# A change to a kernel

A Trainium2 kernel in Tile. Each change is traced through the code before it is run; then its result is given, and at the end why.

## The inputs

From the reference program:

~~~python
D_MODEL = 1024
BATCH = 1
SEQ = 256
DEPTH = 2
CHUNK = 64
SSD_HEAD_DIM = 64
SSD_WIDTH = D_MODEL // 2
SSD_HEADS = SSD_WIDTH // SSD_HEAD_DIM
SSD_GROUPS = 2
SSD_HPG = SSD_HEADS // SSD_GROUPS
SSD_STATE = 64
SSD_CONV = 4
SSD_XBC = SSD_WIDTH + 2 * SSD_GROUPS * SSD_STATE
RWKV_HEAD_DIM = 64
RWKV_WIDTH = D_MODEL // 4
RWKV_HEADS = RWKV_WIDTH // RWKV_HEAD_DIM
RWKV_DECAY_RANK = 32
RWKV_ICLR_RANK = 32
RWKV_GATE_RANK = 64
RWKV_SPLITS = [RWKV_WIDTH, RWKV_WIDTH, RWKV_WIDTH, RWKV_DECAY_RANK, RWKV_ICLR_RANK, RWKV_GATE_RANK]
RWKV_IN = sum(RWKV_SPLITS)
RWKV_GN_EPS = 64e-5
GLA_VALUE_DIM = 64
GLA_WIDTH = D_MODEL // 4
GLA_HEADS = GLA_WIDTH // GLA_VALUE_DIM
GLA_KEY_DIM = GLA_VALUE_DIM // 2
GLA_QK_WIDTH = GLA_HEADS * GLA_KEY_DIM
GLA_GATE_RANK = 16
GLA_GATE_TEMP = 16.0
MIX_WIDTH = SSD_WIDTH + RWKV_WIDTH + GLA_WIDTH
IN_SPLITS = [SSD_WIDTH, SSD_XBC, SSD_HEADS, RWKV_IN, GLA_QK_WIDTH, GLA_QK_WIDTH, GLA_WIDTH, GLA_WIDTH, GLA_GATE_RANK]
N_GROUPS = 4
~~~

The reference program's inputs, by name, type and shape:

~~~text
x: float32 [1, 256, 1024]
ln_in_g: float32 [1024]
ln_in_b: float32 [1024]
w_in: float32 [2, 1024, 2968]
ssd_conv_w: float32 [2, 4, 768]
ssd_conv_b: float32 [2, 768]
ssd_dt_bias: float32 [2, 8]
ssd_a_log: float32 [2, 8]
ssd_d: float32 [2, 8]
ssd_norm_g: float32 [2, 512]
rwkv_mu: float32 [2, 896]
rwkv_w0: float32 [2, 256]
rwkv_w2: float32 [2, 32, 256]
rwkv_a0: float32 [2, 256]
rwkv_a2: float32 [2, 32, 256]
rwkv_g2: float32 [2, 64, 256]
rwkv_k_k: float32 [2, 256]
rwkv_k_a: float32 [2, 256]
rwkv_r_k: float32 [2, 4, 64]
rwkv_ln_g: float32 [2, 256]
rwkv_ln_b: float32 [2, 256]
gla_w_a2: float32 [2, 16, 128]
gla_b_a: float32 [2, 128]
gla_norm_g: float32 [2, 256]
w_out: float32 [2, 1024, 1024]
ln1_g: float32 [2, 1024]
ln1_b: float32 [2, 1024]
moe_w_rg: float32 [2, 1024, 4]
moe_b_rg: float32 [2, 4]
moe_w_re: float32 [2, 1024, 32]
moe_b_re: float32 [2, 32]
moe_w_gate: float32 [2, 32, 1024, 512]
moe_w_up: float32 [2, 32, 1024, 512]
moe_w_down: float32 [2, 32, 512, 1024]
ln2_g: float32 [2, 1024]
ln2_b: float32 [2, 1024]
~~~

## The kernel

This version passes the check below. Parts that the changes do not touch are left out, as marked.

~~~python
import math
from contextlib import ExitStack, nullcontext
import concourse.bass as bass
import concourse.tile as tile
from concourse import mybir
from concourse.bass import ds
from concourse._compat import with_exitstack
F32 = mybir.dt.float32
F32R = mybir.dt.float32r
I32 = mybir.dt.int32
AF = mybir.ActivationFunctionType
OP = mybir.AluOpType
AX = mybir.AxisListType
L, T, D = 2, 256, 1024
N_IN = 2968
NE, FF = 32, 512
CAP = 32
QE = 4
NR = 5
NX = 3
NH = 10
PB = dict(r=3, d=3, s=2)
WB = dict(x=1, r=27, d=9, s=7, sh=4)
PRI = ("r", "side", "s", "g", "d")
LS = 2
GO = 0
CAP_R = 2.5
KW = 0.7
DL = 4
NA = 3
GR = 2
KINDS = ("R", "R", "X", "X", "R", "rrrr", "rrrr", "rrrr", "R", "rrrd", "H", "H", "R", "H", "H", "H", "ddds",
         "X", "rrrr", "rrrr", "rrrr")
ISSUE = 17
HH = 2
CN = 1
ZT = "r"
ZZ = "r"
COLS = dict(r=(1288, 256), v=(1800, 256), bc=(1024, 256), x0=(512, 256), x1=(768, 256), gg=(2696, 256), z0=(0, 256),
            z1=(256, 256), gk=(2312, 128), gv=(2440, 256))
ORDER = ("r", "v", "bc", "x0", "x1", "gk", "gv", "gg", "z0", "z1")
OUTS = (0, 1, 2, 3)
RS0 = 2
RES = 1
PR = 0
XG = (0, 1, 2)
LX = 1
WE = 1
SP = 2
FIRST = "lrq"
FT = "ddds"
FRONT = 1
SMB = 1
LNEXP = "natural_log_exp_and_others"
SUBV = 2
SV = 4
QO = (1, 0, 0, 1)
ALPHA = math.sqrt(2.0)
CDEC = math.exp(-0.5)
PP = {}
_o = 0
for _n, _c in [("cw", 24), ("cb", 6), ("sng", 4), ("mu", 7), ("w0", 2), ("a0", 2), ("kk", 2),
               ("ka", 2), ("rk", 2), ("lng", 2), ("lnb", 2), ("ba", 1), ("gng", 2), ("D", 4),
               ("g1", 8), ("b1", 8), ("gx", 8), ("bx", 8)]:
    PP[_n] = _o
    _o += _c
NPP = _o
CC = {}
_o = 0
for _n, _c in [("ident", 128), ("eps", 6), ("sel", 8), ("ones", 128), ("strict", 128), ("blk", 128),
               ("iota", 64), ("big", 72), ("sel16", 8)]:
    CC[_n] = _o
    _o += _c
NCC = _o
for _n, _c in [("m384", 384), ("neg", 128), ("lev", 192), ("half", 2), ("cen", 128), ("rmask", 128), ("pad", 62)]:
    CC[_n] = _o
    _o += _c
NCM = _o
NC0 = 142
@with_exitstack
def hybrid_trunk(ctx, tc, x, w_in, w_sm, pp, sw, rows, w_r, lnv, cst, w_out,
                 w_gate, w_up, w_down, out, dbg=None, stages=None):
    nc = tc.nc
    const = ctx.enter_context(tc.tile_pool(name="const", bufs=1))
    ring = ctx.enter_context(tc.tile_pool(name="ring", bufs=NR))
    hring = ctx.enter_context(tc.tile_pool(name="hring", bufs=NH))
    wk = ctx.enter_context(tc.tile_pool(name="wk", bufs=1))
    sm = ctx.enter_context(tc.tile_pool(name="sm", bufs=SMB))
    psp = ctx.enter_context(tc.tile_pool(name="psp", bufs=8, space=bass.MemoryType.PSUM))
    def shaped(t, shape):
        n = 1
        for s in shape:
            n *= s
        v = t[:, 0:n]
        if len(shape) == 2:
            v = v.rearrange("p (a b) -> p a b", a=shape[0])
        elif len(shape) == 3:
            v = v.rearrange("p (a b c) -> p a b c", a=shape[0], b=shape[1])
        elif len(shape) == 4:
            v = v.rearrange("p (a b c d) -> p a b c d", a=shape[0], b=shape[1], c=shape[2])
        return v
    cur = ["x"]
    def ps(*shape, tag=None):
        t = tag or cur[0]
        t = "r" if t == "x" else t
        return shaped(psp.tile([128, 512], F32, tag="ps_" + t, name="ps", bufs=PB[t]), shape)
    def w512(*shape, name="w", tag=None):
        t = tag or cur[0]
        return shaped(wk.tile([128, 512], F32, tag="w_" + t, name=name, bufs=WB[t]), shape)
    def w256(*shape, name="w", tag=None):
        t = (tag or cur[0]) + "h"
        return shaped(wk.tile([128, 264], F32, tag="w_" + t, name=name, bufs=WB[t]), shape)
    def wide(name):
        return ring.tile([128, 2048], F32, tag="xs", name=name, bufs=NX)
    def quarters_of(v):
        return [[v[:, (2 * t + n) * 512:(2 * t + n + 1) * 512] for n in range(2)] for t in range(2)]
    def quarters(name, tag=None):
        return [[w512(512, name=name, tag=tag) for n in range(2)] for t in range(2)]
    def small(n, name, bufs=None, dt=F32):
        return sm.tile([128, n], dt, tag=name, name=name, bufs=bufs)
# ... lines 121 to 123 left out
    def chain_t(i):
        if last_t[0] is not None:
            after(i, last_t[0])
        last_t[0] = i
    def act(out, in_, func, **kw):
        i = nc.scalar.activation(out, in_, func, **kw)
        if func in tabs:
            chain_t(i)
        return i
    def tables(name):
        chain_t(nc.scalar.preload_act_table_set(name))
    def after(a, b):
        tc.add_manual_dep(a.ins, b.ins.name, mybir.DependencyInfo(mybir.DependencyClass.NoSync,
                                                                  mybir.DependencyReason.DATA), reason="order")
    V = nc.vector
    G = nc.gpsimd
    class Line:
        def __init__(self, eng):
            self.eng, self.last = eng, None
        def __getattr__(self, name):
            def issue(*a, **k):
                return self.put(getattr(self.eng, name)(*a, **k))
            return issue
        def put(self, i):
            if self.last is not None:
                after(i, self.last)
            self.last = i
            return i
    Q = dict(P=Line(nc.tensor), A=Line(nc.scalar), V=Line(V), G=Line(G))
    flat = lambda a: a.rearrange("p a b -> p (a b)")
    def dump(name, ap):
        if dbg and name in dbg:
            nc.sync.dma_start(out=dbg[name], in_=ap)
    def dump_h(name, h):
        if dbg and name in dbg:
            for t in range(2):
                for n in range(2):
                    nc.sync.dma_start(out=dbg[name][:, t, n * 512:(n + 1) * 512], in_=h[t][n])
    xin = quarters_of(wide("h"))
    for t in range(2):
        for n in range(2):
            nc.sync.dma_start(out=xin[t][n], in_=x[0, t * 128:(t + 1) * 128, n * 512:(n + 1) * 512])
    C = const.tile([128, NCC], F32, name="C")
    P = const.tile([128, L, NPP], F32, name="P")
    ROWS = const.tile([128, L, 52], F32, name="ROWS")
# ... lines 169 to 190 left out
    def c(name, n=None, off=0):
        o = CC[name] + off
        return C[:, o:o + n]
# ... lines 194 to 198 left out
    HS = [slice(0, 64), slice(64, 128)]
    def p_(l, name, i=0, n=1):
        o = PP[name] + i
        return P[:, l, o:o + n]
    GB = const.tile([128, L, 2, 8], F32, name="GB")
    SEL = const.tile([64, 8], F32, name="SEL")
    IDR = const.tile([128, 128], F32, name="IDR")
    half, scaled, normed, powed = {}, [None], [None], [None]
    def stats(h, t, n):
        if t not in half:
            half[t] = small(2 * 6, "bst%d" % t).rearrange("p (c s) -> p c s", c=2), set()
        half[t][1].add(n)
        i = V.bn_stats(out=half[t][0][:, n, :], in_=h[t][n])
        if t and scaled[0] is not None:
            after(i, scaled[0])
    def norm_stats(h, t):
        for n in range(2):
            if t not in half or n not in half[t][1]:
                stats(h, t, n)
        stv = half.pop(t)[0]
        mv = small(2, "bmv%d" % t)
        rs = small(3, "brs%d" % t)
        V.bn_aggr(out=mv, in_=flat(stv))
        i = V.tensor_scalar(rs[:, 0:1], mv[:, 1:2], 1e-5, None, op0=OP.add)
        scaled[0] = i
        powed[0] = G.tensor_tensor(out=rs[:, 1:2], in0=rs[:, 0:1], in1=mhalf, op=OP.pow)
        return mv[:, 0:1], rs[:, 1:2], rs[:, 2:3]
    def normalize(h, dst, t, st=None):
        mean, rstd, nm = st or norm_stats(h, t)
        i = V.scalar_tensor_tensor(nm, mean, -1.0, rstd, op0=OP.mult, op1=OP.mult)
        normed[0] = V.tensor_scalar(dst[t][0], h[t][0], mean, rstd, op0=OP.subtract, op1=OP.mult)
        if st and t == 0:
            after(i, scaled[0])
            after(normed[0], scaled[0])
        act(dst[t][1], h[t][1], AF.Identity, scale=rstd, bias=nm)
    DP = const.tile([128, L, 41], F32, name="DP")
    def setup():
        G.tensor_copy(out=IDR.bitcast(F32R), in_=ident)
        for l in range(L):
            G.tensor_scalar(DP[:, l, 0:7], p_(l, "mu", 0, 7), -1.0, 1.0, op0=OP.mult, op1=OP.add)
            G.tensor_scalar(DP[:, l, 7:11], p_(l, "w0", 0, 4), 0.5, None, op0=OP.mult)
            G.tensor_scalar(DP[:, l, 11:13], p_(l, "ka", 0, 2), 0.5, None, op0=OP.mult)
            for o, n, k in ((15, "D", 4), (19, "sng", 4), (23, "gng", 2)):
                G.tensor_scalar(DP[:, l, o:o + k], p_(l, n, 0, k), 0.5, None, op0=OP.mult)
            G.tensor_scalar(DP[:, l, 25:41], p_(l, "g1", 0, 16), ALPHA, None, op0=OP.mult)
            G.tensor_scalar(DP[:, l, 13:15], p_(l, "ka", 0, 2), -0.5, 1.0, op0=OP.mult, op1=OP.add)
    last_x = [None, None]
    rows_gb = []
    def transposed(src, h, g, b, between):
        pt = [ps(2, 256, tag="rrrs"[kq]) for kq in range(4)]
        st = [norm_stats(src, t) for t in range(2)]
        for t in range(2):
            normalize(src, h, t, st[t])
            for k in range(8):
                nc.tensor.transpose(pt[k // 2][:, k % 2, t * 128:(t + 1) * 128],
                                    h[t][k // 4][:, (k % 4) * 128:(k % 4 + 1) * 128], ident)
        o = [w512(2, 256, name="xT", tag="r") for kq in range(4)]
        hi, lo = ([v[:, kq * 512:(kq + 1) * 512].rearrange("p (a b) -> p a b", a=2) for kq in range(4)]
                  for v in (wide("xh"), wide("xl")))
        def evac(kq):
            for a in range(2):
                k = kq * 2 + a
                if kq % 2:
                    V.tensor_scalar(o[kq][:, a], pt[kq][:, a], g[:, k:k + 1], b[:, k:k + 1], op0=OP.mult, op1=OP.add)
                else:
                    act(o[kq][:, a], pt[kq][:, a], AF.Identity, scale=g[:, k:k + 1], bias=b[:, k:k + 1])
        def parts(kq):
            if kq % 2:
                last_x[kq // 2] = act(hi[kq].bitcast(F32R), o[kq], AF.Copy)
            else:
                V.tensor_copy(out=hi[kq].bitcast(F32R), in_=o[kq])
            (G if kq in XG else V).tensor_tensor(out=lo[kq].bitcast(F32R), in0=o[kq], in1=hi[kq], op=OP.subtract)
        for kq in (0, 2):
            evac(kq)
            evac(kq + 1)
            parts(kq)
            parts(kq + 1)
        between()
        return [(hi[k // 2][:, k % 2].bitcast(F32R), lo[k // 2][:, k % 2].bitcast(F32R), o[k // 2][:, k % 2]) for k in range(8)]
    def affine(h, gi):
        for n in range(2):
            for i, op in ((0, OP.mult), (1, OP.add)):
                r = w512(512, name="lnv", tag="d")
                nc.scalar.dma_start(out=r, in_=bass.AP(tensor=lnv.tensor, offset=lnv.offset + (gi + i) * D + n * 512,
                                                       ap=[[0, 128], [1, 512]]))
                for t in range(2):
                    G.tensor_tensor(out=h[t][n], in0=h[t][n], in1=r, op=op)
                yield
    def bcast_rows():
        r, w = w512(512, name="lnr", tag="s"), wide("lnv")
        for n in range(2):
            for i in range(2):
                q = 32 * (2 * n + i)
                nc.gpsimd.dma_start(out=r[q:q + 1], in_=bass.AP(
                    tensor=lnv.tensor, offset=lnv.offset + (4 * L + i) * D + n * 512, ap=[[512, 1], [1, 512]]))
        for n in range(2):
            rows_gb.append([w[:, (2 * n + i) * 512:(2 * n + i + 1) * 512] for i in range(2)])
            for i in range(2):
                q = 32 * (2 * n + i)
                p = ps(512, tag="r")
                mm(p, lhsT=ones[q:q + 1], rhs=r[q:q + 1])
                act(rows_gb[n][i], p, AF.Copy)
    def finish(h, rows):
        st = [norm_stats(h, t) for t in range(2)]
        o = quarters_of(wide("h"))
        def scaled_(t, n):
            return V.scalar_tensor_tensor(o[t][n], h[t][n], st[t][0], rows[n][0], op0=OP.subtract, op1=OP.mult)
        def store(t, n):
            (nc.scalar if QO[2 * t + n] else nc.sync).dma_start(out=out[0, t * 128:(t + 1) * 128, n * 512:(n + 1) * 512], in_=o[t][n])
        def shifted(t, n, eng):
            i = eng.scalar_tensor_tensor(o[t][n], o[t][n], st[t][1], rows[n][1], op0=OP.mult, op1=OP.add)
            store(t, n)
            return i
        mean, rstd, nm = st[0]
        i = V.scalar_tensor_tensor(nm, mean, -1.0, rstd, op0=OP.mult, op1=OP.mult)
        j = scaled_(0, 0)
        after(j, i)
        after(j, scaled[0])
        act(o[0][1], h[0][1], AF.Identity, scale=rstd, bias=nm)
        after(G.tensor_tensor(out=o[0][1], in0=o[0][1], in1=rows[1][0], op=OP.mult), powed[0])
        i = shifted(0, 0, V)
        after(scaled_(1, 1), i)
        G.tensor_tensor(out=o[0][1], in0=o[0][1], in1=rows[1][1], op=OP.add)
        store(0, 1)
        scaled_(1, 0)
        shifted(1, 1, V)
        shifted(1, 0, V)
    def slot():
        return ring.tile([128, 2048], F32, tag="w", name="wslot")
    nsub = [0]
    last = [None]
    def split(w, eng=None):
        n = w.shape[1:]
        hi = shaped(hring.tile([128, 1024], F32, tag="wh", name="whi"), n)
        i = act(hi.bitcast(F32R), w, AF.Copy)
        if last[0] is not None:
            after(i, last[0])
        last[0] = i
        nsub[0] += 1
        if eng is None:
            eng = G if nsub[0] % SUBV == 0 and nsub[0] > SV else V
        lo = shaped(hring.tile([128, 1024], F32, tag="wh", name="wlo"), n)
        i = eng.tensor_tensor(out=lo.bitcast(F32R), in0=w, in1=hi, op=OP.subtract)
        if eng is V and normed[0] is not None:
            after(i, normed[0])
        return hi.bitcast(F32R), lo.bitcast(F32R)
    def mm3(out, lhs, rhs, start, stop):
        return (mm(out, lhsT=lhs[0], rhs=rhs[0], start=start, stop=False),
                mm(out, lhsT=lhs[0], rhs=rhs[1], start=False, stop=False),
                mm(out, lhsT=lhs[1], rhs=rhs[0], start=False, stop=stop))
    def load_in(l, c0, n):
        v = slot()[:, 0:8 * n]
        nc.sync.dma_start(out=v.rearrange("p (k c) -> p k c", k=8),
                          in_=w_in[l, :, c0:c0 + n].rearrange("(k p) c -> p k c", p=128))
        return v, n
    def blocks(l):
        r = []
        for q in range(NE // QE):
            es = range(QE * q, QE * q + QE)
            r += [w[l, e, i * 512:(i + 1) * 512, :] for w in (w_gate, w_up) for i in range(2) for e in es]
            r += [w_down[l, e, i * 256:(i + 1) * 256, :] for i in range(2) for e in es]
        return r
    order = [None]
    def fetch(out, in_):
        i = nc.sync.dma_start(out=out, in_=in_)
        if order[0]:
            if order[0] is not True:
                after(i, order[0])
            order[0] = i
    def load_rows(src, kind):
        k, n = src.shape[0] // 128, src.shape[1]
        src = src.rearrange("(p k) c -> p (k c)", p=128)
        if kind in "RX":
            v = slot() if kind == "R" else wide("wwide")
            fetch(v, src)
            return [v[:, j * 512:(j + 1) * 512] for j in range(4)]
        if kind == "H":
            r = []
            for i in range(2):
                v = hring.tile([128, 1024], F32, tag="wh", name="whalf")
                fetch(v, src[:, i * 1024:(i + 1) * 1024])
                r += [v[:, 0:512], v[:, 512:1024]]
            return r
        r = []
        for j in range(4):
            v = w512(512, name="wq", tag=kind[j])
            fetch(v, src[:, j * 512:(j + 1) * 512])
            r.append(v)
        return r
    class Weights:
        def __init__(self, l):
            self.w, self.wp, self.k = {}, {}, {}
            nsub[0] = 0
            for i, (n, o, k) in enumerate([("lrq", 2056, 256), ("k", 1544, 256)] + [(n, *COLS[n]) for n in ORDER]):
                v, k = load_in(l, o, k)
                self.w[n] = v.rearrange("p (k c) -> p k c", k=8)
                constants(l, i, self.k)
            for i in OUTS:
                v = slot().rearrange("p (k c) -> p k c", k=2)
                nc.sync.dma_start(out=v, in_=w_out[l, i * 256:(i + 1) * 256, :].rearrange("(k p) c -> p k c", p=128))
                self.w[i] = v
            self.order = [(n, m) for n in self.w for m in range(1 if n == "gk" else 2)]
        def ahead(self, n, eng=None):
            while self.order and len(self.wp) < n:
                n_, m = self.order.pop(0)
                w = self.w[n_]
                self.wp[n_, m] = split(w[:, m] if isinstance(n_, int) else w[:, m * 4:(m + 1) * 4] if n_ == "gv"
                                       else w[:, :, m * 128:(m + 1) * 128], eng)
        def parts(self, nm, m):
            while (nm, m) not in self.wp:
                self.ahead(len(self.wp) + 1)
            r = self.wp.pop((nm, m))
            self.ahead(NA)
            return r
    def mixer(l, h, xT, gi, W, WR):
        clock, blocked = [0.0], set()
        class Shared(dict):
            def __setitem__(self, k, v):
                dict.__setitem__(self, k, v)
                at[k] = clock[0] + DL
                blocked.clear()
        at = {}
        sh = Shared()
        SW = W.k["sw"]
        m384, tri, neg = W.k[0][:, 0:384], W.k[0][:, 0:128], W.k[0][:, 384:512]
        cen, rmask = W.k[1][:, 194:322], W.k[1][:, 322:450]
        QD = [w512(4, 4, 32, name="QD", tag="r") for b in range(2)]
        for b in range(2):
            G.memset(QD[b], 0.0)
        def proj(nm, nm_=2):
            p = ps(2, 256)
            for m in range(nm_):
                wp = W.parts(nm, m)
                if nm == FIRST and m == 0:
                    for j, (a, b) in enumerate(((0, 0), (1, 0), (0, 1))):
                        for k in range(8):
                            mm(p[:, m, :], lhsT=wp[a][:, k], rhs=xT[k][b], start=(j + k == 0), stop=(j + k == 9))
                    yield 2.6, 0, 1
                    continue
                for k in range(8):
                    mm3(p[:, m, :], [a[:, k] for a in wp], xT[k], k == 0, k == 7)
                    if k % GR == GR - 1:
                        yield 0.33 * GR, 0, 1
            return p
        mu = lambda i: p_(l, "mu", i)
        om = lambda i: DP[:, l, i:i + 1]
        def shift(dst, p, i):
            act(dst, p, AF.Copy, scale=om(i))
            V.scalar_tensor_tensor(dst[:, 1:256], p[:, 0:255], mu(i), dst[:, 1:256], op0=OP.mult, op1=OP.add)
        q2 = lambda a: a.rearrange("p (q c) t -> p q (c t)", q=2)
        def rwkv():
# ... lines 450 to 510 left out
            AR = [w512(2, 2, 2, 64, name="AR") for g in range(2)]
# ... lines 512 to 521 left out
            yield 0.9, 4.5
            lo, hi = ([slice(o, o + 32) for o in q] for q in ((0, 64), (32, 96)))
            TM, TA, XY = (w512(2, 8, 32, name=n) for n in ("TM", "TA", "XY"))
            Tm, TT, aT, aL = TM[:, 0], TM[:, 1], TA[:, 0], TA[:, 1]
            lev = lambda s: W.k[1][:, None, 32 * s:32 * s + 32].to_broadcast([128, 8, 32])
            cbs = [(c_, b) for c_ in range(4) for b in range(2)]
            blocks_ = [(q[a], w) for q in (lo, hi) for w in range(8) for a in range(2)]
            acopy = lambda out, in_: act(out, in_, AF.Copy)
            pb = ps(2, 8, 32)
            for q in range(2):
                for w, (c_, b) in enumerate(cbs):
                    for a, hs in enumerate(HS):
                        x, y = ar(hs, b, c_, 0)[:, 32 * q:32 * q + 32], bh[hs, 4 * b + c_]
                        if q == 0:
                            mm(pb[lo[a], 1, w], lhsT=x, rhs=y[:, 0:32])
                        else:
                            mm(pb[hi[a], :, w], lhsT=x, rhs=y.rearrange("p (e t) -> p e t", e=2))
            V.tensor_tensor(out=Tm, in0=pb[:, 1], in1=lev(0), op=OP.mult)
            V.tensor_tensor(out=Tm, in0=Tm, in1=lev(5), op=OP.add)
            V.transpose(out=aT, in_=pb[:, 1])
            V.transpose(out=TT, in_=Tm)
            for a in range(2):
                acopy(aL[hi[a]], pb[hi[a], 0])
            yield 1.3, 1
            rm0 = rmask[:, 0:64]
# ... lines 547 to 550 left out
            RB = [[w512(4, 2, 64, name="RB") for a in range(2)] for b in range(2)]
            BK = [w512(4, 2, 64, name="BK") for b in range(2)]
            PV = [w512(4, 2, 64, name="PV") for b in range(2)]
            KR = [w512(4, 64, name="KR") for a in range(2)]
            AZ = [w512(2, 2, 2, 64, name="AZ") for g in range(2)]
            rm1 = rmask[:, 64:128]
            bc4 = lambda v, hs: v[hs][:, None, :].to_broadcast([hs.stop - hs.start, 4, 64])
            ALL = slice(0, 128)
            def ends(x, pos):
                for b in range(2):
                    us = slice(4 * b, 4 * b + 4)
                    G.tensor_tensor(out=BK[b][:, :, (b + pos) % 2], in0=x[:, us],
                                    in1=ecw[:, us, 63:64].to_broadcast([128, 4, 64]), op=OP.mult)
# ... lines 564 to 630 left out
            for s in range(1, 5):
                X = XY[:, s % 2]
# ... lines 633 to 643 left out
            TF = w512(4, 2, 64, name="TF")
            TC = w512(4, 2, 64, name="TC")
# ... lines 646 to 648 left out
            Y = XY[:, 1]
            p = ps(8, 32)
            for w in range(8):
                for a in range(2):
                    mm(p[lo[a], w], lhsT=aL[hi[a], w], rhs=TT[hi[a], w])
            for a in range(2):
                (V.tensor_copy, acopy)[a](out=Y[lo[a]], in_=p[lo[a]])
            yield 0.7, 0.6
            p = ps(8, 32)
            for w in range(8):
                for a in range(2):
                    mm(p[hi[a], w], lhsT=Y[lo[a], w], rhs=Tm[lo[a], w])
            for a in range(2):
                (V.tensor_copy, acopy)[a](out=tf[hi[a], :, 0:32], in_=p[hi[a]])
            yield 0.7, 0.6
            p = ps(4, 2, 64)
# ... lines 665 to 670 left out
            PQ = w512(4, 2, 64, name="PQ")
# ... lines 672 to 682 left out
            GT = w512(8, 64, name="GT")
# ... lines 684 to 698 left out
            N = w512(8, 64, name="N")
            act(N, p, AF.Copy)
            yield 1.6, 1
            S = [None, N.rearrange("p (q c) t -> p q c t", q=2)[:, :, 0, :]]
# ... lines 703 to 736 left out
        def small_proj():
            pd = ps(256)
            for k in range(8):
                g = slice(32 * (k % 4), 32 * (k % 4) + 32)
                mm(pd[g], lhsT=W.k["wsm"][:, k], rhs=xT[k][2], start=(k < 4), stop=(k >= 4))
            dga = w256(256, name="dga", tag="s")
            V.tensor_copy(out=dga, in_=pd)
            sh["dga"] = dga
            yield 0.8, 0, 1
# ... lines 746 to 758 left out
        RT = []
# ... lines 760 to 793 left out
        def prep():
# ... lines 795 to 847 left out
            Q = w256(8, 32, name="Q")
# ... lines 849 to 858 left out
        def need(*keys):
            while any(k not in sh for k in keys):
                yield None
            yield 0, max(at[k] for k in keys) - clock[0]
        def ssd():
# ... lines 864 to 866 left out
            CB = []
# ... lines 868 to 933 left out
        def linear():
# ... lines 935 to 937 left out
            KB = []
            for bg in range(3):
                t = w512(4, 128, name="KB") if bg == 0 else w512(2, 256, name="KB")
                n, nb, b0 = (128, 4, 0) if bg == 0 else (256, 2, 2 + 2 * bg)
                for i in range(nb):
                    V.tensor_scalar(t[:, i], cum[:, 1:1 + n], rb[:, b0 + i:b0 + i + 1], -60.0, op0=OP.subtract, op1=OP.max)
                act(t, t, AF.Exp, scale=-1.0)
                V.tensor_tensor(out=t, in0=t, in1=kT[:, None, 0:n].to_broadcast([128, nb, n]), op=OP.mult)
                KB += [t[:, i] for i in range(nb)]
            vg = sh["vg"]
            yield 0, 4
# ... lines 949 to 985 left out
        F = []
        def out_proj(a, n0):
# ... lines 988 to 992 left out
            wp = [W.parts(n0, m) for m in range(2)]
            hi, lo = w512(2, 256, name="yh"), w512(2, 256, name="yl")
            act(hi.bitcast(F32R), a, AF.Copy)
            V.tensor_tensor(out=lo.bitcast(F32R), in0=a, in1=hi, op=OP.subtract)
            ap = [hi.bitcast(F32R), lo.bitcast(F32R)]
            for t in range(2):
                for n in range(2):
                    p = ps(512) if i < 2 else F[t][n]
                    for m in range(2):
                        j = mm3(p, [v[:, m, t * 128:(t + 1) * 128] for v in ap],
                                [v[:, n * 512:(n + 1) * 512] for v in wp[m]], m == 0 and i < 3,
                                i != 2 and m == 1)
                        if i == 3 and t == 1:
                            if n + m:
                                after(j[0], Q["P"].last)
                            Q["P"].last = j[2]
                    if i == 0:
                        V.scalar_tensor_tensor(h[t][n], h[t][n], ALPHA, p, op0=OP.mult, op1=OP.add)
                    elif i == 1 or i == 3 and t == 0:
                        V.tensor_tensor(out=h[t][n], in0=p, in1=h[t][n], op=OP.add)
                    if i == 3 and t == 1 and n == 0:
                        V.tensor_tensor(out=h[1][0], in0=p, in1=h[1][0], op=OP.add)
                        RT.append([turn(h[0], n_) for n_ in range(2)])
                yield 2.6, 0
        def projections():
            yield from dense()
            for n0 in OUTS:
                yield from need("o%d" % n0)
                yield from out_proj(sh["o%d" % n0], n0)
# ... lines 1022 to 1044 left out
        while streams:
            live = [q for q in streams if q[0] not in blocked]
            assert live, (sorted(blocked), list(sh), [(q[0], q[3]) for q in streams])
            ready = [q for q in live if q[3] <= clock[0]]
            if credit <= 0:
# ... lines 1050 to 1063 left out
            clock[0] += d[0]
            credit = credit - d[0] if q[1] == "r" and len(d) == 2 else min(CAP_R, credit + KW * d[0])
            q[3] = clock[0] + LS * d[1]
        cur[0] = "x"
# ... lines 1068 to 1081 left out
    def turn(v, n):
        p = ps(4, 128, tag="sr"[n])
        for k in range(4):
            Q["P"].transpose(p[:, k], v[n][:, k * 128:(k + 1) * 128], ident)
        a = w512(4, 128, name="zT", tag=ZT)
        Q["A"].activation(a, p, AF.Copy)
        return a
    def moe(l, src, part, early, WR, RT):
# ... lines 1090 to 1093 left out
        PE, A, DV, GP = Q["P"], Q["A"], Q["V"], Q["G"]
        h, h1 = src, src[1]
        zh, zl = quarters("z", ZZ), quarters("z", ZZ)
        lgG = small(8, "lgG").rearrange("p (t g) -> p t g", t=2)
# ... lines 1098 to 1104 left out
        def logits(t, n, a):
            for k in range(4):
                PE.matmul(pl[t], lhsT=a[:, k], rhs=WR[:, 4 * n + k, :], start=(n + k == 0), stop=(n * k == 3))
        def moments(t):
            DV.bn_aggr(out=mv[t], in_=flat(bst[t]))
            DV.tensor_scalar(rs[t][:, 0:1], mv[t][:, 1:2], 1e-5, None, op0=OP.add)
            GP.tensor_tensor(out=rs[t][:, 1:2], in0=rs[t][:, 0:1], in1=mhalf, op=OP.pow)
        def shift_(t):
            DV.scalar_tensor_tensor(rs[t][:, 2:3], mv[t][:, 0:1], -1.0, rs[t][:, 1:2], op0=OP.mult, op1=OP.mult)
        def offset(t):
            lu[t] = small(36, "lu%d" % t)
            DV.scalar_tensor_tensor(lu[t], su[:, 1], rs[t][:, 2:3], su[:, 0], op0=OP.mult, op1=OP.add)
        def scores(t):
            r = rs[t][:, 1:2]
            DV.scalar_tensor_tensor(lgG[:, t], pl[t][:, 0:4], r, lu[t][:, 0:4], op0=OP.mult, op1=OP.add)
            DV.scalar_tensor_tensor(lgE[:, 4 * t:4 * t + 4].rearrange("p u e -> p (u e)"), pl[t][:, 4:36], r,
                                    lu[t][:, 4:36], op0=OP.mult, op1=OP.add)
        by4 = lambda v: v.rearrange("p (m j) -> p j m", j=4)
        to4 = lambda v: v.rearrange("p (j m) -> p j m", j=4)
        def whole(t, n):
            A.activation(h[t][n], h[t][n], AF.Identity, scale=rs[t][:, 1:2], bias=rs[t][:, 2:3])
        def upper(t, n):
            A.activation(to4(zh[t][n]).bitcast(F32R), by4(h[t][n]), AF.Copy)
        def lower(t, n):
            return (V if t + n else DV).tensor_tensor(out=to4(zl[t][n]).bitcast(F32R), in0=by4(h[t][n]), in1=to4(zh[t][n]), op=OP.subtract)
# ... lines 1130 to 1158 left out
        def residual(t, n):
            p = ps(4, 128, tag="r" if t * 2 + n < RS0 else "s")
            for k in range(4):
                if 2 * t + n < RS0:
                    PE.transpose(p[:, k], h[t][n][:, k * 128:(k + 1) * 128], ident)
                    continue
                for a in range(2):
                    mm(p[:, k], lhsT=zp[a][t][n][:, k * 128:(k + 1) * 128], rhs=IDR.bitcast(F32R), start=(a == 0), stop=(a == 1))
            e = w512(4, 128, name="res", tag="s")
            for k in range(4):
                if 2 * t + n < RS0:
                    A.activation(e[:, k], p[:, k], AF.Identity, scale=DP[:, l, 25 + 4 * n + k:26 + 4 * n + k],
                                 bias=DP[:, l, 33 + 4 * n + k:34 + 4 * n + k])
                else:
                    act(e[:, k], p[:, k], AF.Identity, scale=gba[:, 4 * n + k:4 * n + k + 1], bias=gba[:, 8 + 4 * n + k:9 + 4 * n + k])
            yield
            for k in range(4):
                if 2 * t + n < RS0:
                    PE.matmul(acc[t][n][:, k * 128:(k + 1) * 128], lhsT=e[:, k], rhs=ident, start=(k == 0), stop=False)
                else:
                    mm(acc[t][n][:, k:512:4], lhsT=e[:, k], rhs=ident, start=False, stop=False)
# ... lines 1180 to 1184 left out
        def first_max(v, u, n, off, nm):
            run = small(u * n, nm + "r").rearrange("p (u n) -> p u n", u=u)
            V.tensor_tensor_scan(flat(run), c("big", u * n, off), flat(v), -3e38, op0=OP.min, op1=OP.max)
            yield
            top = tops[nm]
            V.tensor_tensor(out=top[:, :, 1:n + 1], in0=run, in1=run[:, :, n - 1:n].to_broadcast([128, u, n]), op=OP.is_equal)
            yield
            oh = small(u * n, nm + "o").rearrange("p (u n) -> p u n", u=u)
            V.tensor_tensor(out=oh, in0=top[:, :, 1:n + 1], in1=top[:, :, 0:n], op=OP.subtract)
            return run[:, :, n - 1], oh
# ... lines 1195 to 1201 left out
            V.tensor_reduce(out=gw, in_=ge, axis=AX.X, op=OP.add)
            yield
            V.reciprocal(out=gw, in_=gw)
            yield
            gww = small(8, "gww").rearrange("p (t n) -> p t n", t=2)
            V.tensor_tensor(out=gww, in0=og, in1=gw[:, :, None].to_broadcast([128, 2, 4]), op=OP.mult)
            return og, gww
        def experts():
            m1, o1 = yield from first_max(lgE, 8, 8, 0, "e")
            sel2 = small(64, "sel2").rearrange("p (u e) -> p u e", e=8)
            V.scalar_tensor_tensor(sel2, o1, -1e30, lgE, op0=OP.mult, op1=OP.add)
            yield
            m2, o2 = yield from first_max(sel2, 8, 8, 0, "f")
            return m1, o1, m2, o2
        runs, res = [group(), experts()], [None, None]
        while any(r is None for r in res):
            for i in range(2):
                if res[i] is None:
                    try:
                        next(runs[i])
                    except StopIteration as e:
                        res[i] = e.value
        (og, gww), (m1, o1, m2, o2) = res
        ou = og.rearrange("p t g -> p (t g)")[:, :, None].to_broadcast([128, 8, 8])
        SE = small(64, "SE").rearrange("p (u e) -> p u e", e=8)
        V.tensor_tensor(out=SE, in0=o1, in1=o2, op=OP.add)
        sel_ = V.tensor_tensor(out=SE, in0=SE, in1=ou, op=OP.mult)
        SE = SE.rearrange("p u e -> p (u e)")
        pr = ps(64)
        PE.matmul(pr[:, 0:32], lhsT=strict, rhs=SE[:, 0:32], start=True, stop=True)
        PE.matmul(pr[:, 32:64], lhsT=strict, rhs=SE[:, 32:64], start=True, stop=False)
        PE.matmul(pr[:, 32:64], lhsT=ones, rhs=SE[:, 0:32], start=False, stop=True)
        for t, n in ((0, 1), (1, 0)):
            after(lower(t, n), sel_)
        RM = small(64, "RM").rearrange("p (t n) -> p t n", t=2)
        ranks = V.scalar_tensor_tensor(RM.rearrange("p t n -> p (t n)"), pr, 1.0, SE, op0=OP.add, op1=OP.mult)
        after(lower(1, 1), ranks)
        def gates():
            q = small(8, "qv")
            V.tensor_tensor(out=q, in0=m2, in1=m1, op=OP.subtract)
            A.put(act(q, q, AF.Exp))
            w1 = small(8, "w1")
            V.tensor_scalar(w1, q, 1.0, None, op0=OP.add)
            V.reciprocal(out=w1, in_=w1)
            V.tensor_tensor(out=w1, in0=w1, in1=gww.rearrange("p t g -> p (t g)"), op=OP.mult)
            V.tensor_tensor(out=q, in0=w1, in1=q, op=OP.mult)
            i = V.tensor_tensor(out=o1, in0=o1, in1=w1[:, :, None].to_broadcast([128, 8, 8]), op=OP.mult)
            after(i, oh_)
            V.tensor_tensor(out=o2, in0=o2, in1=q[:, :, None].to_broadcast([128, 8, 8]), op=OP.mult)
            GA = small(64, "GA").rearrange("p (u e) -> p u e", e=8)
            V.tensor_tensor(out=GA, in0=o1, in1=o2, op=OP.add)
            return GA.rearrange("p (t g) e -> p t (g e)", t=2)
        def most():
            pn = ps(32)
            mm(pn, lhsT=ones, rhs=SE[:, 0:32], start=True, stop=False)
            mm(pn, lhsT=ones, rhs=SE[:, 32:64], start=False, stop=True)
            cnt = small(1, "cnt")
            V.tensor_reduce(out=cnt, in_=pn, axis=AX.X, op=OP.max)
            cnti = small(1, "cnti", dt=I32)
            V.tensor_copy(out=cnti, in_=cnt)
            return cnti
        iota = c("iota", CAP)[:, None, :].to_broadcast([128, 2 * QE, CAP])
        srcs = iter(blocks(l)[len(early):])
        nb = 6 * NE - len(early) - QE
        tail = ["H"] * (NH // 2) if l + 1 < L else []
        kinds = iter(((["R", "H"] * nb)[:nb - len(tail)]) + tail)
        for i in range(ISSUE, len(early)):
            early[i] = load_rows(*early[i])
        order[0] = None
        def take():
            return early.pop(0) if early else load_rows(next(srcs), next(kinds))
        def load(n):
            r = []
            for w in range(n):
                v = [take() for i in range(2 * QE)]
                r.append([[v[j], v[QE + j]] for j in range(QE)])
            return r
        def load_last():
            v = [take() for j in range(QE)]
            b = [next(srcs).rearrange("(p k) c -> p (k c)", p=128) for j in range(QE)]
            t = [[None] * 4 for j in range(QE)]
            for q in (0, 2, 1, 3):
                for j in range(QE):
                    t[j][q] = w512(512, name="wq", tag="r")
                    nc.sync.dma_start(out=t[j][q], in_=b[j][:, q * 512:(q + 1) * 512])
            return [[v[j], t[j]] for j in range(QE)]
        xg, ohf, GA, cnti, oh_ = [], None, None, None, None
        ES = [slice(j * CAP, (j + 1) * CAP) for j in range(QE)]
        def gather(q):
            nonlocal xg, ohf, oh_
            ohf = w512(2, 2 * QE, CAP, name="oh", tag="d")
            oh = ohf.bitcast(F32R)
            for t in range(2):
                oh_ = V.tensor_tensor(out=oh[:, t], in0=iota,
                                in1=RM[:, t, QE * q:QE * q + 2 * QE, None].to_broadcast([128, 2 * QE, CAP]), op=OP.is_equal)
            xg = []
            for kq in range(4):
                p = ps(2, 256, tag="rs"[kq % 2])
                for i in range(2):
                    k = kq * 2 + i
                    for a in range(2):
                        for t in range(2):
                            mm(p[:, i, :], lhsT=zp[a][t][k // 4][:, k % 4 * 128:k % 4 * 128 + 128],
                               rhs=oh[:, t].rearrange("p a b -> p (a b)"), start=(t + a == 0), stop=(t + a == 2))
                a = w512(2, 256, name="xg", tag="d")
                for i in range(2):
                    k = kq * 2 + i
                    g, b = GB[:, l, 0, k:k + 1], GB[:, l, 1, k:k + 1]
                    if kq % 2:
                        act(a[:, i], p[:, i], AF.Identity, scale=g, bias=b)
                    else:
                        V.tensor_scalar(a[:, i], p[:, i], g, b, op0=OP.mult, op1=OP.add)
                xg.append(a)
            if q == 0:
                for v in rr:
                    next(v, None)
        def up(q, Wg, Wu):
            o = q % 2 * 128
            ohp = [ohf[:, t].rearrange("p a b -> p (a b)")[:, o:o + 128] for t in range(2)]
            pg, pu = ps(512), ps(512)
            for pp_, Wx in ((pg, Wg), (pu, Wu)):
                for k in range(8):
                    for j, es in enumerate(ES):
                        mm(pp_[es], lhsT=xg[k // 2][:, k % 2, o + es.start:o + es.stop],
                           rhs=Wx[j][k // 4][k % 4], start=(k == 0), stop=(k == 7))
            hh = w512(512, name="hh", tag="s")
            act(hh, pg, AF.Silu)
            for i in range(HH):
                w = slice(512 // HH * i, 512 // HH * (i + 1))
                V.tensor_tensor(out=hh[:, w], in0=pu[:, w], in1=hh[:, w], op=OP.mult)
            pgt = ps(256 + QE, tag="s")
            for t in range(2):
                nc.tensor.transpose(pgt[:, t * 128:(t + 1) * 128], ohp[t], ident)
            for t in range(2):
                mm(pgt[:, 256:256 + QE], lhsT=ohp[t], rhs=GA[:, t, QE * q:QE * q + QE], start=(t == 0), stop=(t == 1))
            gT = w256(256, name="gT", tag="s")
            V.tensor_copy(out=gT.bitcast(F32R), in_=pgt[:, 0:256])
            gs = small(1, "gs", bufs=2)
            for j, es in enumerate(ES):
                V.tensor_copy(out=gs[es], in_=pgt[es, 256 + j:257 + j])
            pt = ps(4, 128)
            hT = w512(4, 128, name="hT", tag="s")
            for i in range(HH):
                w = slice(4 // HH * i, 4 // HH * (i + 1))
                for j in range(w.start, w.stop):
                    nc.tensor.transpose(pt[:, j, :], hh[:, j // 2 * 256 + j % 2:j // 2 * 256 + 256:2], ident)
                act(hT[:, w], pt[:, w], AF.Copy)
            return hT, gT.bitcast(F32R), gs
        def down(q, Wd, hT, gT, gs):
            last = q == NE // QE - 1
            py = [None, None]
            for i in range(2 if last else 1):
                for n in range(2):
                    if i == 0:
                        py[n] = ps(512)
                    for k in (2 * i, 2 * i + 1) if last else range(4):
                        for j, es in enumerate(ES):
                            mm(py[n][es], lhsT=hT[:, k, es],
                               rhs=Wd[j][k // 2][k % 2 * 2 + n], start=(k == 0), stop=(k == 3))
                    if last:
                        continue
                    weigh(q, n, py[n], gT, gs)
            if last:
                for n in range(2):
                    weigh(q, n, py[n], gT, gs)
        def weigh(q, n, py, gT, gs):
            last = q == NE // QE - 1
            yh, yl = w512(512, name="yy", tag="s"), w512(512, name="yy", tag="s")
            act(yh.bitcast(F32R), py, AF.Copy, scale=gs)
            V.scalar_tensor_tensor(yl.bitcast(F32R), py, gs, yh, op0=OP.mult, op1=OP.subtract)
            for t in range(2):
                for k, v in enumerate((yh, yl)):
                    mm(acc[t][n], lhsT=gT[:, t * 128:(t + 1) * 128], rhs=v.bitcast(F32R),
                       start=(q + k == 0 and 2 * t + n >= RS0), stop=(q + k == NE // QE))
                if last and n == 0:
                    stats(acc, t, n)
        for q in range(NE // QE):
            last = q == NE // QE - 1
            W3 = load(2) + ([load_last()] if last else load(1))
            if q % 2 == 0:
                gather(q)
            if l == L - 1 and last:
                bcast_rows()
            if q == 0:
                GA = gates()
            r = residual(*divmod(q - RES + RS0, 2)) if 0 <= q - RES < 4 - RS0 else iter(())
            next(r, None)
            u = up(q, *W3[:2])
            next(r, None)
            if q == CN:
                cnti = most()
            down(q, W3[2], *u)
        return acc, zp, RM, GA, cnti
    def overflow(l, zp, hs, RM, GA, cnti):
        v = nc.values_load(cnti[0:1, 0:1], min_val=0, max_val=T)
        with tc.If(v > CAP):
            ro = small(64, "ovr", bufs=1)
            go = small(64, "ovg", bufs=1)
            V.tensor_copy(out=ro, in_=RM.rearrange("p t n -> p (t n)"))
            V.tensor_copy(out=go, in_=GA.rearrange("p t n -> p (t n)"))
            rov = ro.rearrange("p (t n) -> p t n", t=2)
            gov = go.rearrange("p (t n) -> p t n", t=2)
            with tc.For_i(0, NE, 1) as e:
                for base in range(CAP, T, 64):
                    nb = 64
                    oh = w512(2, nb, name="soh", tag="d")
                    gh = w512(2, nb, name="sgh", tag="d")
                    rs_ = small(2, "srs")
                    V.tensor_scalar(rs_, rov[:, :, 0], float(-base), None, op0=OP.add)
                    for t in range(2):
                        V.tensor_scalar(oh[:, t], c("iota", 64), rs_[:, t:t + 1], None, op0=OP.is_equal)
                        V.tensor_scalar(gh[:, t], oh[:, t], gov[:, t, 0:1], None, op0=OP.mult)
                    pgt = ps(256)
                    for t in range(2):
                        nc.tensor.transpose(pgt[0:nb, t * 128:(t + 1) * 128], gh[:, t], ident)
                    gT = w512(256, name="sgT", tag="d")
                    V.tensor_copy(out=gT[0:nb], in_=pgt[0:nb])
                    p = ps(8, nb)
                    for k in range(8):
                        for t in range(2):
                            for a in range(2):
                                mm(p[:, k, :], lhsT=zp[a][t][k // 4][:, (k % 4) * 128:(k % 4 + 1) * 128].bitcast(F32),
                                   rhs=oh[:, t], start=(t + a == 0), stop=(t + a == 2))
                    xg = w512(8, nb, name="sxg", tag="d")
                    for k in range(8):
                        V.tensor_scalar(xg[:, k], p[:, k], GB[:, l, 0, k:k + 1], GB[:, l, 1, k:k + 1], op0=OP.mult, op1=OP.add)
                    res = []
                    for w in (w_gate, w_up):
                        p = ps(512)
                        for k in range(8):
                            wt = w512(512, name="swt", tag="r")
                            nc.sync.dma_start(out=wt, in_=w[l, ds(e, 1), k // 4 * 512:k // 4 * 512 + 512, :].rearrange(
                                "o (p j) f -> j p (o f)", j=4)[k % 4])
                            mm(p[0:nb], lhsT=xg[:, k, :], rhs=wt, start=(k == 0), stop=(k == 7))
                        res.append(p)
                    hh = w512(512, name="shh", tag="s")
                    act(hh[0:nb], res[0][0:nb], AF.Silu)
                    V.tensor_tensor(out=hh[0:nb], in0=res[1][0:nb], in1=hh[0:nb], op=OP.mult)
                    pt = ps(4, nb)
                    for j in range(4):
                        nc.tensor.transpose(pt[:, j, :], hh[0:nb, j * 128:(j + 1) * 128], ident[0:nb, 0:nb])
                    hT = w512(4, nb, name="shT", tag="s")
                    V.tensor_copy(out=hT, in_=pt)
                    for n in range(2):
                        py = ps(512)
                        for k in range(4):
                            wt = w512(512, name="swt", tag="r")
                            nc.sync.dma_start(out=wt, in_=w_down[l, ds(e, 1), k * 128:(k + 1) * 128, n * 512:(n + 1) * 512].rearrange("o p f -> p (o f)"))
                            mm(py[0:nb], lhsT=hT[:, k, :], rhs=wt, start=(k == 0), stop=(k == 3))
                        yy = w512(512, name="syy", tag="s")
                        V.tensor_copy(out=yy[0:nb], in_=py[0:nb])
                        for t in range(2):
                            po = ps(512)
                            mm(po, lhsT=gT[0:nb, t * 128:(t + 1) * 128], rhs=yy[0:nb])
                            ya = w512(512, name="sya", tag="s")
                            V.tensor_copy(out=ya, in_=po)
                            V.tensor_tensor(out=hs[t][n], in0=ya, in1=hs[t][n], op=OP.add)
# ... lines 1459 to 1462 left out
            for t in range(2):
                stats(hs, t, 0)
    src, h, gi, W = xin, xin, 0, Weights(0)
    def between():
        if l > 0:
            W.ahead(WE, V)
    for l in range(L):
        xT = transposed(src, h, p_(l, "gx", 0, 8), p_(l, "bx", 0, 8), between)
        if l == 0:
            setup()
        last[0] = last_x[LX]
        WR = w512(8, 36, name="WR", tag="x")
        nc.sync.dma_start(out=WR, in_=w_r[l].rearrange("(k p) c -> p k c", p=128))
        F, part, RT = mixer(l, h, xT, gi, W, WR)
        if stages == "mixer":
            break
        early, order[0] = list(zip(blocks(l), KINDS)), True
        for i in range(ISSUE):
            early[i] = load_rows(*early[i])
        acc, zp, RM, GA, cnti = moe(l, F, part, early, WR, RT)
        overflow(l, zp, acc, RM, GA, cnti)
        if l + 1 < L:
            W = Weights(l + 1)
            src, h, gi = acc, quarters_of(wide("h")), 4 + 4 * l
    if stages is None:
        finish(acc, rows_gb)
# ... lines 1489 to 1520 left out
    def put(n, v):
        cst[:, CC[n]:CC[n] + v.shape[1]] = v
# ... lines 1523 to 1544 left out
_ORDER = ["x", "w_in", "w_sm", "pp", "sw", "rows", "w_r", "lnv", "cst", "w_out", "w_gate", "w_up", "w_down"]
def kernel(**inputs):
    import concourse.bacc as _bacc
    import concourse.tile as _tile
    from concourse import mybir as _mybir
    from concourse.bass_utils import run_bass_kernel_spmd as _run
    arrays = _layout(inputs)
    nc = _bacc.Bacc("TRN2", target_bir_lowering=False, num_devices=1)
    args = [nc.dram_tensor(f"in_{n}_dram", arrays[n].shape, _mybir.dt.from_np(arrays[n].dtype),
                           kind="ExternalInput").ap() for n in _ORDER]
    out = nc.dram_tensor("out_0_dram", (1, T, D), F32, kind="ExternalOutput").ap()
    with _tile.TileContext(nc) as tc:
# ... lines 1557 to 1560 left out
~~~

## The check

Each version is built for the chip and then run in the instruction-level simulator with its race detector on. The run must end, and the outputs must be finite and agree with the reference within bounds. A version can fail by a data race, a semaphore race, a deadlock, NaN or inf, wrong values, a read of memory that it has not written, or a refusal by the build. The simulator fills memory that was never written with NaN and refuses most reads of bytes that still belong to an earlier tile. Tile gives a tile its slot at its first write; tiles of one tag take their slots in the order in which the code first writes them, while other ready work may be reordered; a deadlock over slots is found when the kernel is built.

## Change 1, to the kernel above

~~~diff
--- before.py
+++ after.py
@@ -18,7 +18,7 @@
 QE = 4
 NR = 5
 NX = 3
-NH = 10
+NH = 5
 PB = dict(r=3, d=3, s=2)
 WB = dict(x=1, r=27, d=9, s=7, sh=4)
 PRI = ("r", "side", "s", "g", "d")
@@ -329,7 +329,8 @@
     last = [None]
     def split(w, eng=None):
         n = w.shape[1:]
-        hi = shaped(hring.tile([128, 1024], F32, tag="wh", name="whi"), n)
+        v = hring.tile([128, 2048], F32, tag="wh", name="wparts")
+        hi, lo = shaped(v, n), shaped(v[:, 1024:2048], n)
         i = act(hi.bitcast(F32R), w, AF.Copy)
         if last[0] is not None:
             after(i, last[0])
@@ -337,7 +338,6 @@
         nsub[0] += 1
         if eng is None:
             eng = G if nsub[0] % SUBV == 0 and nsub[0] > SV else V
-        lo = shaped(hring.tile([128, 1024], F32, tag="wh", name="wlo"), n)
         i = eng.tensor_tensor(out=lo.bitcast(F32R), in0=w, in1=hi, op=OP.subtract)
         if eng is V and normed[0] is not None:
             after(i, normed[0])
@@ -368,17 +368,10 @@
     def load_rows(src, kind):
         k, n = src.shape[0] // 128, src.shape[1]
         src = src.rearrange("(p k) c -> p (k c)", p=128)
-        if kind in "RX":
-            v = slot() if kind == "R" else wide("wwide")
+        if kind in "RXH":
+            v = slot() if kind == "R" else wide("wwide") if kind == "X" else hring.tile([128, 2048], F32, tag="wh", name="wring")
             fetch(v, src)
             return [v[:, j * 512:(j + 1) * 512] for j in range(4)]
-        if kind == "H":
-            r = []
-            for i in range(2):
-                v = hring.tile([128, 1024], F32, tag="wh", name="whalf")
-                fetch(v, src[:, i * 1024:(i + 1) * 1024])
-                r += [v[:, 0:512], v[:, 512:1024]]
-            return r
         r = []
         for j in range(4):
             v = w512(512, name="wq", tag=kind[j])
@@ -1263,8 +1256,8 @@
         iota = c("iota", CAP)[:, None, :].to_broadcast([128, 2 * QE, CAP])
         srcs = iter(blocks(l)[len(early):])
         nb = 6 * NE - len(early) - QE
-        tail = ["H"] * (NH // 2) if l + 1 < L else []
-        kinds = iter(((["R", "H"] * nb)[:nb - len(tail)]) + tail)
+        tail = ["X"] * NX + ["H"] * NH if l + 1 < L else ["R", "H"] * 5
+        kinds = iter((list("RHRHXRHRHXRHX" * nb)[:nb - len(tail)]) + tail)
         for i in range(ISSUE, len(early)):
             early[i] = load_rows(*early[i])
         order[0] = None
~~~

### Trace

1. The diff, hunk by hunk.
- `NH` 10 to 5: slot count of pool `hring`, tag "wh".
- `split`, first hunk: one [128, 2048] tile "wparts" holds `hi` (columns 0:1024) and `lo` (1024:2048).
- `split`, second hunk: the separate `lo` tile goes.
- `load_rows`: kind "H" becomes one [128, 2048] "wh" tile with one DMA, returned as four 512-column views.
- `moe`: `tail` and `kinds` now hold "X" blocks, which take slots of tag "xs" (`bufs=NX`, 3); the "w" ring has `NR` = 5.

2. Space. Before: 10 × 4096 B = 40960 B per partition. After: 5 × 8192 B = 40960 B. Both users of "wh" are now 2048 wide, and "xs" keeps its three slots, so the total is unchanged.

3. `split`. The parts are [8,128], [4,256] for "gv" and [1024] for `w_out`, each 1024 elements. `shaped(v, n)` takes `t[:, 0:n]`, giving columns 0:1024; `shaped(v[:, 1024:2048], n)` gives 1024:2048. `act(hi.bitcast(F32R), w, AF.Copy)` writes `hi` and claims the slot; `tensor_tensor(out=lo..., in0=w, in1=hi)` reads `w` and `hi` and writes disjoint bytes. The offset 4096 B is aligned, and engines and dtypes are as before. Does the ring hold fewer parts? Ten slots held five hi/lo pairs; five slots hold five pairs. `NA` = 3 ahead plus the two of `wp = [W.parts(n0, m) for m in range(2)]` is 5, which fits exactly. The removed tile carried no manual edge; both `after` calls remain.

4. Kind "H". Old views: half 0 columns 0:512 and 512:1024, then half 1; that is source columns j·512:(j+1)·512 for j = 0..3. New: `v[:, j * 512:(j + 1) * 512]` after `fetch(v, src)`, the same bytes in the same order. Is `kind in "RXH"` true for the four-letter kinds? "rrrr", "rrrd", "ddds" are not substrings, so they still reach the quarter path. `fetch` chains one DMA fewer. `KINDS` has "H" at indices 10, 11, 13, 14, 15: five blocks, all gate or up of q = 0, in five slots.

5. Counts. `len(early)` is 21 (`zip` with `KINDS`); `nb` = 192 − 21 − 4 = 167. Takes per layer: 7·24 + 16 + 4 = 188 = 21 + 167, so `kinds` is exactly consumed. Stream index i is block 21 + i. Layer 0: tail of 8, pattern on i = 0..158. Layer 1: tail of 10, pattern on i = 0..156. The 13-long pattern has R at 0, 2, 5, 7, 10, H at 1, 3, 6, 8, 11, X at 4, 9, 12: five R, five H, three X, equal to the slots, so pattern block i reuses the slot of block i − 13.

6. Do the rings deadlock in the steady state? In `up`, `rhs=Wx[j][k // 4][k % 4]` reads blocks 0-3 (k 0..3), then 4-7, then up blocks 8-11 and 12-15; `down` reads 16-19 at k 0, 1 and 20-23 at k 2, 3, for both n. A block is free after its group of four, except in `down`, where eight are live across n. Eight consecutive blocks lie within distance 13, so each waited slot belongs to a block whose matmuls were written earlier. The load for q = 1 waits only on matmuls of q = 0.

7. First trips. Blocks 21, 22, 23 are R, H, R. Early R blocks are 0, 1, 4, 8, 12 and early H blocks 10, 11, 13, 14, 15, all released by `up(0)`. Early X blocks are 2, 3, 17. The first new X is i = 4, block 25 (gate of q = 1), then 30 and 33.

8. Who else holds "xs"? `xin = quarters_of(wide("h"))` is `h` through the mixer, beside `wide("xh")` and `wide("xl")`: three slots. In `moe`, `h, h1 = src, src[1]` with `src` = F; `zh, zl = quarters("z", ZZ)` are tag "r" tiles. Suspicion: if `h` stays live in an "xs" slot, how many slots remain? Printed reads of `h` in `moe` are `whole`, `upper`, `lower` and the `residual` transposes for `2 * t + n < RS0`, run through `rr` by q = 0; the residuals of q = 1, 2 read `zp`. `acc[t][n]` is a matmul output, so PSUM. By q = 1 the printed lines leave "xs" to weights. Even with two slots, blocks 25 and 30 sit in different groups, and 33 follows 25's release.

9. Layer 0 tail. i = 156, 157, 158 are R, H, R (156 = 12·13); i = 159-161 X, i = 162-166 H. For q = 7 the base block is 168, i = 147: gate 147-154, up 155-162, down first halves 163-166. Pattern X falls at 147, 152, 155. Up group 155-158 is X, R, H, R; group 159-162 is X, X, X, H. Blocks 159, 160, 161 take the slots of 147, 152, 155; 155 is read only at k = 0..3 of `pu`, which precede k = 4..7, and needs nothing behind 161 on the sync queue. H before 162: 149, 151, 154, 157, and 146; 162 reuses 146, 163-166 reuse 149, 151, 154, 157, all read in `up`. `load_last` quarters use tag "r" as before. Five H live at most.

10. Layer boundary. `quarters_of(wide("h"))`, "xh", "xl" of layer 1 are first written after the X tail, whose blocks are released by `up(7)`. `W.ahead(WE, V)` splits need a "wh" slot, freed by `down(7)` at the latest. Neither waits on later code.

11. Layer 1 tail and `bcast_rows`. Pattern to i = 156, X at 147, 152, 155; i = 157-166 alternate R, H. At q = 7 `W3 = load(2) + ...` is written before `bcast_rows()`, whose `wide("lnv")` is first written by `act(rows_gb[n][i], p, AF.Copy)`. All three "xs" slots are then taken by 147, 152, 155. The activation needs the release of one, and 147 is read by `pg` matmuls of `up(7)`, written after `bcast_rows`. Is that a cycle? Those matmuls need `xg` from `gather(6)`, already done, and a `ps(512)` tile for `pg`. Its tag is `cur[0]` = "x" mapped to "r", with `PB["r"]` = 3.

12. That PSUM tag decides it. `bcast_rows` takes four tiles `p = ps(512, tag="r")`, each written by `mm(p, lhsT=ones[q:q + 1], rhs=r[q:q + 1])` and read only by the activation into "lnv". Tiles of one tag are first written in code order, so `pg` comes after all four; the fourth needs a slot freed by the first activation. That activation waits for an "xs" slot, and "lnv" is ordered after 147, 152, 155, whose only readers are `pg` and `pu` matmuls. The cycle: "lnv" write → release of 147 → `pg` matmul → "ps_r" slot → first `p` released → "lnv" write. Check of the indices: 147 = 11·13 + 4, 152 = 143 + 9, 155 = 143 + 12, all below 157. A different `cur[0]` in `moe` is not printed; `cur[0] = "x"` ends the mixer. Blocks 147, 152, 155 get their slots from 142, 139, 134 after q = 6, before "lnv" by tag order.

13. Remaining: `finish` takes `wide("h")` beside "lnv", which alone would fit. Tail R/H blocks 157-166 reuse slots at distance 10 or more.

14. Weighing. Steps 2-10 close. Step 12 is a slot cycle on every schedule, fixed by tag order, and should be found when the kernel is built. The left-out start of `moe` is the only doubt. The forecast is a deadlock.

Verdict before the run: it deadlocks (chance of passing: 6 in 100).

### Result

The version deadlocked.

~~~text
DeadlockException: Deadlock detected!
Tile ps_8634 (needed by I-8635, InstMatmult from kernel.py::299) is waiting for a slot of tag 'ps_r' of pool 'psp' (bufs=3); all of that tag's slots are held by ps_8625, ps_8628, ps_8631.
Tile lnv_8620 (needed by I-8627, InstActivation from kernel.py::129) is waiting for a slot of tag 'xs' of pool 'ring' (bufs=3); all of that tag's slots are held by wwide_8547, wwide_8557, wwide_8563.
Tile wslot_8571 (needed by I-8572, InstDMACopy from kernel.py::363) is waiting for a slot of tag 'w' of pool 'ring' (bufs=5); all of that tag's slots are held by wslot_8549, wslot_8553, wslot_8559, wslot_8565, wslot_8567.
Tile wring_8577 (needed by I-8578, InstDMACopy from kernel.py::363) is waiting for a slot of tag 'wh' of pool 'hring' (bufs=5); all of that tag's slots are held by wring_8551, wring_8555, wring_8561, wring_8569, wring_8573.
If the tiles on a line above must be live at the same time, raise bufs= for their tag or give some of them another tag.
  line 1549, in kernel: with _tile.TileContext(nc) as tc:
~~~

## Trying a fix

Step 12 found this cycle. `lnv_8620` waits behind `wwide_8547`, `wwide_8557` and `wwide_8563`, blocks 147, 152, 155. `ps_8634`, the fourth `bcast_rows` tile, waits behind three others and bars `pg`. The layer 1 tail must keep "X" out of q = 7.

~~~diff
--- before.py
+++ after.py
@@ -1257,5 +1257,5 @@
         srcs = iter(blocks(l)[len(early):])
         nb = 6 * NE - len(early) - QE
-        tail = ["X"] * NX + ["H"] * NH if l + 1 < L else ["R", "H"] * 5
+        tail = ["X"] * NX + ["H"] * NH if l + 1 < L else ["R", "H"] * 10
         kinds = iter((list("RHRHXRHRHXRHX" * nb)[:nb - len(tail)]) + tail)
         for i in range(ISSUE, len(early)):
~~~

The layer 1 pattern now ends at i = 146, so its last X blocks are 134, 139 and 142, all read in q = 6. "lnv" and the final "h" can take their slots. The twenty ring blocks of q = 7 alternate R and H at reuse distance 10, within five slots each. The count stays 167 and space is unchanged. A race or another fault hidden by the build failure remains the smaller risk. Chance of passing: 88 in 100.

The patched version passed the check.

The build and the simulator passed the patched version; it was not run on a chip. The patch cures the fault and adds no ordering edge. It gives up the "X" blocks of the last expert group in layer 1. The cause's "must keep "X" out of q = 7" is too strong: one free 'xs' slot for "lnv" suffices. The forecast's "at reuse distance 10" is false for blocks 147 to 152, at 12 or 11.

## Why change 1 failed

The deciding rule is Tile's slot rule, stated with the check: tiles of one tag are first written in code order, and each waits for a free slot. A tag's slots are never freed when the readers of all of them stand behind another tag's tile that itself waits for a slot which only the waiting write can free. Here `pg` comes after the fourth `p` of `bcast_rows` in tag 'ps_r', whose three slots are freed only by activations into "lnv".

In the passing kernel the same call was safe because `kinds` held only "R" and "H", so no weight block held 'xs' at q = 7.

On a chip. The build stops while the instructions are being ordered, so no program exists and nothing reaches a chip.

The trace in hindsight. Step 12 decided it, built on step 11.

Step 13 is false in "reuse slots at distance 10 or more". In the failing version the R blocks are 148, 150, 153, 156, 157, 159, 161, 163 and 165, so 165 reuses 156, at distance 9. This is harmless, since 156 is read in `up` and 165 in `down`.

Step 6 is false in "The load for q = 1 waits only on matmuls of q = 0". That load is blocks 24-47, and at distance 13 blocks 37-47 wait for blocks 24-34, which `up` of q = 1 reads. This is harmless too, since those matmuls are written before the ones that read the waiting blocks. Step 12 lists the earlier holders in reverse order: 147 follows 134, 152 follows 139 and 155 follows 142.

Step 8 rested on left-out lines for `F` and `acc`. The message lists only wwide tiles as holders of 'xs', which settles that doubt at the point of failure. The patched version keeps layer 0's `kinds` as changed, and layer 1's up to index 146. Its pass supports what steps 9 and 10 conclude, and step 6 for the part of the pattern that is kept.

To carry over. When a change routes streamed tiles into a tag that other code also allocates from, list what holds that tag's slots at each such allocation. Then check whether the readers that would free them stand behind it in another tag's first-write order, and whether that tag has enough slots to reach them without it.
